# A change to a kernel

A Trainium2 kernel in raw Bass. Each change is traced through the code before it is run; then its result is given, and at the end why.

## The inputs

From the reference program:

~~~python
D_MODEL = 1024
BATCH = 1
SEQ = 256
DEPTH = 2
N_MIXERS = 2
N_META = 16
GRID_W = 64
NA_KH = 8
NA_KW = 16
NA_HEADS = 16
NA_HEAD_DIM = D_MODEL // NA_HEADS
DA_HEADS = 8
DA_HEAD_DIM = D_MODEL // (2 * DA_HEADS)
T5_BUCKETS = 32
T5_MAX_DIST = 128
Q_BLOCK = 128
D_FF = int(math.ceil(8 * D_MODEL / 3 / 128)) * 128
FFN_RES = 0.5
RMS_EPS = 1e-6
N_A_LAYERS = (DEPTH + 1) // 2
N_B_LAYERS = DEPTH // 2
DEPTH_2 = 1
MIX_WIDTH = D_MODEL
ATT_HEADS = 8
ATT_HEAD_DIM = 64
ATT_W = ATT_HEADS * ATT_HEAD_DIM
ROPE_DIM = ATT_HEAD_DIM // 4
ROPE_THETA = 500000.0
MOBA_BLOCK = 256
MOBA_TOPK = 3
Q_BLOCK_2 = 64
MLSTM_HEADS = 4
MLSTM_QK_DIM = 64
MLSTM_V_DIM = 128
ML_QK_W = MLSTM_HEADS * MLSTM_QK_DIM
ML_V_W = MLSTM_HEADS * MLSTM_V_DIM
MLSTM_CHUNK = 64
D_FF_2 = 4 * D_MODEL
EPS = 1e-6
IN_SPLITS = (ATT_W, ATT_W, ATT_W, ML_QK_W, ML_QK_W, ML_V_W, ML_V_W, MLSTM_HEADS, MLSTM_HEADS)
IN_WIDTH = 3 * ATT_W + 2 * ML_QK_W + 2 * ML_V_W + 2 * MLSTM_HEADS
_drawn_inputs = setup_inputs
def setup_inputs(seed=0):
    out = dict(first_inputs(seed))
    for name, value in second_inputs(seed + 1).items():
        if name != "x":
            out[name + "_2"] = value
    return out
def setup_inputs(seed=0):
    import zlib
    import numpy as np
    out = dict(_drawn_inputs(seed))
    spreads = {}
    factors = {'da_subln_g': 3.53,
     'g_mix_pre_2': 3.539,
     'b_igate_2': 64.0,
     'g_mlstm_out_2': 74.02,
     'g_mix_post_2': 16.738,
     'g_mlp_pre_2': 54.027,
     'g_mlp_post_2': 80.216}
    for name, (base, spread) in spreads.items():
        noise = np.random.default_rng([zlib.crc32(name.encode()), seed]).standard_normal(out[name].shape)
        drawn = base * np.exp(spread * noise) if base else spread * noise
        out[name] = __import__('jax').numpy.asarray(drawn.astype(out[name].dtype))
    for name, factor in factors.items():
        out[name] = (out[name] * factor).astype(out[name].dtype)
    return out
~~~

## The kernel

This version passes the check below. Parts that the changes do not touch are left out, as marked.

~~~python
import math
from contextlib import ExitStack
import numpy as np
import concourse.bass as bass
from concourse import mybir
ALU = mybir.AluOpType
ACT = mybir.ActivationFunctionType
AX_X = mybir.AxisListType.X
F32 = mybir.dt.float32
F32R = mybir.dt.float32r
I32 = mybir.dt.int32
P = 128
D = 1024
DC = D // P
NX = 256
NM = 16
NT = NX + NM
# ... lines 18 to 20 left out
EPS = 1e-6
# ... lines 22 to 35 left out
G_NA_BQKV = 96
G_NA_BO = 120
# ... lines 38 to 42 left out
G_SUBLN = 164
G_COLS = 165
SUBS = [
# ... lines 46 to 49 left out
NA, DA, MIX, MLP = 1, 4, 6, 7
# ... lines 51 to 60 left out
SPLIT_IN, SPLIT_HEADS = split_counts()
class Phase:
    def __init__(self, panel, group, panels, groups):
        self.p0, self.a0, self.panels, self.groups = panel, group, panels, groups
# ... lines 65 to 78 left out
PHASES = phases()
# ... lines 80 to 88 left out
    ph = PHASES[phase_index]
# ... lines 90 to 93 left out
def program(nc, A, out):
    with ExitStack() as ctx:
        def sem(name):
            return ctx.enter_context(nc.semaphore(name))
        start = (nc.sbuf_base + 63) // 64 * 64
        cursor = [start]
        def sb(name, shape, dt=F32, at=None):
            cur = cursor if at is None else at
            t = nc.alloc_sbuf_tensor_at(name, shape, dt, offset=cur[0])
            cur[0] += (4 * int(np.prod(shape[1:])) + 63) // 64 * 64
            return t
# ... lines 105 to 109 left out
        x_hi = sb("x_hi", [P, DC, NT], F32R)
        x_lo_at = cursor[0]
        x_lo = sb("x_lo", [P, DC, NT], F32R)
        y_at = cursor[0]
        y = sb("y", [P, DC, NT])
# ... lines 115 to 117 left out
        sq = sb("sq", [P, 2, 2, NT])
        sq_sum = sb("sq_sum", [P, 2, NT])
        rstd = sb("rstd", [P, 2, NT])
        sd = sb("sd", [P, NT])
        floor = sb("floor", [P, NT])
# ... lines 123 to 128 stand in the diff
        row_recip = sb("row_recip", [P, 32])
        neg_max = sb("neg_max", [P, 32])
# ... lines 131 to 138 left out
        end = bias_at + 32 * NT * 4
        assert end <= nc.sbuf_usable_end, (end, nc.sbuf_usable_end)
# ... lines 141 to 161 left out
        assert c[0] <= z_at + 8 * NT * 4
        c = [region + 2 * (FF2 // P) * NX * 4]
        out_rows = sb("out_rows", [P, 2, D], F32, c)
        scaled_rows = sb("scaled_rows", [P, 2, D], F32, c)
        assert c[0] <= end
        c = [y_at]
        gain_wide = sb("gain_wide", [P, D], F32, c)
        assert c[0] <= z_at
        c = [sq_at]
        squares = sb("squares", [P, 512], F32, c)
        c = [y_at]
        onehot = sb("onehot", [32, 2 * NT - 1 - NM], F32, c)
        table = sb("table", [32, 8], F32, c)
        rpb_in = sb("rpb_in", [16, BAND_ROWS, BAND_W], F32, c)
# ... lines 176 to 184 stand in the diff
        v_meta = sb("v_meta", [P, D], F32, c)
        after_values = c[0]
        o_meta = sb("o_meta", [NM, D], F32, c)
# ... lines 188 to 190 left out
        assert c[0] <= bias_at
# ... lines 192 to 194 left out
        assert c[0] <= bias_at
        c = [y_at]
        o_rows = sb("o_rows", [P, 2, D], F32, c)
        c = [y_at]
# ... lines 199 to 242 left out
        aux = ctx.enter_context(nc.psum_tensor("aux", [P, 4, 512], F32))
        acc_flat = acc[:, :, :, :].rearrange("p a b n -> p (a b) n")
        ps_sum = aux[:, 2, :]
        ps_post = aux[:, 2, :]
# ... lines 247 to 255 left out
        acc_free = sem("acc_free")
        x_hi_ready = sem("x_hi_ready")
        x_ready = sem("x_ready")
        h_ready = sem("h_ready")
        half_done = sem("half_done")
        h_scaled = sem("h_scaled")
        sq_ready = sem("sq_ready")
        sq_added = sem("sq_added")
# ... lines 264 to 269 stand in the diff
        silu_ready = sem("silu_ready")
        hidf_ready = sem("hidf_ready")
# ... lines 272 to 296 left out
        floor_ready = sem("floor_ready")
# ... lines 298 to 358 left out
        def source(phase_index, i, j):
            k, second = divmod(phase_index, 2)
            k0, nk = parts_of(phase_index)[j]
            if k in (NA, DA, MIX):
                first = {NA: A["na_w_qkv"][0], DA: A["da_w_qkv"][0], MIX: A["w_in_2"][0]}[k]
                last = {NA: A["na_w_o"][0], DA: A["da_w_o"][0], MIX: A["w_out_2"][0]}[k]
# ... lines 365 to 409 left out
            return aux[:, (c + 2) % 4, 0:NX]
        def additions(event):
# ... lines 412 to 417 stand in the diff
            shared = True if n % 2 == 0 else n // 2 in SHARED_OUT
            if shared and isinstance(i, int) and (i, j) == (0, 2):
# ... lines 420 to 428 left out
        def _(sp):
            def load(phase_index, i, j):
# ... lines 431 to 434 left out
                wait(sp, panel_used, p - 3)
# ... lines 436 to 438 left out
            sp.dma_start(meta_rows[:, :], A["meta_tokens"]).then_inc(in_full, 16)
# ... lines 440 to 442 left out
            def tables_out():
                sp.wait_ge(bands_turned, 1)
                sp.dma_start(band_dram, bands[:, :]).then_inc(band_full, 16)
                sp.wait_ge(line_copied, 2)
                sp.dma_start(line_dram, line[:, :]).then_inc(line_full, 16)
# ... lines 448 to 454 left out
            def da_bias_in(hd):
                sp.dma_start(da_bias[:, hd, :, NM:NT],
                             bass.AP(line_dram.tensor, hd * reach, [[1, P], [P, 2], [1, NX]])).then_inc(da_bias_full, 16)
                sp.dma_start(da_bias[:, hd, :, 0:NM],
                             bass.AP(line_dram.tensor, hd * reach + NX, [[1, P], [P, 2], [1, NM]]))\
                    .then_inc(da_bias_full, 16)
            def value_blocks_in():
                sp.wait_ge(blocks_zeroed, 1)
                sp.wait_ge(mixers[NA]["vm_copied"], 1)
                for hd in range(16):
                    g, b = divmod(hd, 8)
                    sp.dma_start(v_blocks[NM * b:NM * b + NM, g, 64 * b:64 * b + 64], v_meta[0:NM, 64 * hd:64 * hd + 64])\
                        .then_inc(blocks_full, 16)
            def between(n, panel):
                if n == 1:
                    if panel < 8:
                        diagonals_in(panel + 8)
# ... lines 472 to 482 stand in the diff
                                     (tail[:, :, :], rows(A["w_in_2"][0])[:, :, 3072:3080])):
                        sp.dma_start(dst, src).then_inc(mix_full, 16)
            for n, ph in enumerate(PHASES):
# ... lines 486 to 492 stand in the diff
                    for j in range(8):
                        load(n, j // 4, j % 4)
                    for i in range(2, 5):
# ... lines 496 to 499 left out
                        if i == 2:
                            tables_out()
                            sp.wait_ge(band_full, 16)
                            for t in range(2):
                                sp.dma_start(na_bias[:, :, t, 0:NM],
# ... lines 505 to 521 left out
            for t in range(2):
                for b in range(2):
                    sp.wait_ge(out_copied, 2 * t + b + 1)
                    sp.dma_start(out[0, P * t:P * t + P, 512 * b:512 * b + 512], out_rows[:, t, 512 * b:512 * b + 512])\
                        .then_inc(out_full, 16)
            sp.wait_ge(out_full, 64)
        @block.tensor
        def _(pe):
# ... lines 530 to 538 left out
            def panel(n, i, j, free, o, chunks, first, last, rhs_hi, rhs_lo, wait_rhs, halfway=None, at=4, inside=None):
                p = i * 4 + (PHASES[n].p0 + j)
                pe.wait_ge(w_lo_ready, p + 1)
                if free is not None:
                    wait(pe, acc_free, free)
# ... lines 544 to 552 left out
            def last_panel(k_, free, chunks, only, rhs_hi, rhs_lo):
                n = 2 * k_ + 1
# ... lines 555 to 557 left out
                if free is not None:
                    pe.wait_ge(acc_free, free)
                for m in range(2):
                    for q, k in enumerate(chunks):
                        w = slice(q * CW + m * P, q * CW + m * P + P)
                        mm = product(out_bank(k_, 1)[:, m, 0:tokens], w_hi[:, p % SLOTS, w], w_lo[:, p % SLOTS, w], rhs_hi[:, k, :],
                                     rhs_lo[:, k, :], only and q == 0, q == len(chunks) - 1)
                    mm.then_inc(panel_used if m else half_done, 1)
                sum_rest(k_, tokens)
# ... lines 567 to 575 stand in the diff
                        in_pieces = n % 2 == 0 and j == 1 and n // 2 - 1 not in (NA, DA, MIX)
                        if in_pieces and k % 2 == 0:
# ... lines 578 to 581 left out
                        if k == 0:
                            if not in_pieces:
                                pe.wait_ge(w_lo_ready, ph.p0 + j + 1)
                            pe.wait_ge(acc_free, ph.a0 - 1 + (1 if n == 2 * NA + 2 else j))
                            if n == 2 * DA + 1:
                                pe.wait_ge(mixers[DA]["evicted"], 14)
                        for m in range(2):
                            w = slice(k * CW + m * P, k * CW + m * P + P)
# ... lines 590 to 595 stand in the diff
                            w = slice(k * CW + m * P, k * CW + m * P + P)
                            mm = nc.tensor.matmul(banks(n, 0, j)[:, m, 0:tokens], w_hi[:, (ph.p0 + j) % SLOTS, w],
                                                  x_lo[:, k, 0:tokens], start=False, stop=k == DC - 1)
                        if k == DC - 1:
                            mm.then_inc(panel_used, 1)
            def opening_panel():
                for part, xs, ready in ((w_hi, x_hi, x_hi_ready), (w_hi, x_lo, x_ready), (w_lo, x_hi, None)):
                    if part is w_lo:
                        pe.wait_ge(w_lo_ready, 1)
                    for k in range(DC):
                        if ready is not None:
                            pe.wait_ge(ready, k + 1)
                        if ready is x_hi_ready and k == 0:
# ... lines 609 to 616 left out
            def table_lines():
                pe.wait_ge(tab_full, 32)
                pe.wait_ge(sd_ready, 1)
# ... lines 620 to 622 left out
            def fourth_panel(k_, tokens):
# ... lines 624 to 626 left out
                for m, bank in enumerate((aux[:, 3, :], acc[:, 1, 1, :])):
                    if m == 1:
                        pe.wait_ge(acc_free, ph.a0 + 2)
# ... lines 630 to 634 left out
            def ready_heads(k_):
                def ready(k):
                    pe.wait_ge(x_ready, SPLIT_HEADS[k_] + k + 1)
# ... lines 638 to 739 left out
            def down_rows(units_before):
                ph = PHASES[2 * MLP + 1]
                for p in range(ph.panels):
                    slot = (ph.p0 + p) % SLOTS
                    last = p == ph.panels - 1
                    pe.wait_ge(w_lo_ready, ph.p0 + p + 1)
                    pe.wait_ge(hid_ready, units_before + p + 1)
                    if last:
                        pe.wait_ge(acc_free, ph.a0)
                        pe.wait_ge(h_scaled, 4 * MLP)
# ... lines 750 to 762 left out
            def sum_all(k_, tokens):
                pe.wait_ge(in_summed, k_ + 1)
                wait(pe, sd_ready, 2 * k_)
                wait(pe, floor_ready, k_)
                nc.tensor.matmul(ps_sum[:, 0:tokens], ones[:, :], sq_sum[:, 0, 0:tokens], start=True, stop=True)\
                    .then_inc(sum_ready, 1)
# ... lines 769 to 782 stand in the diff
            def turn_values(k, b):
                s = mixers[k]
# ... lines 785 to 790 left out
                for c in (2 * b, 2 * b + 1):
# ... lines 792 to 796 left out
                    else:
                        pe.wait_ge(acc_free, ph.a0 + place + 1)
                    if b == 3 and c % 2 == 0:
                        pe.wait_ge(sd_ready, 2 * k + 1)
# ... lines 801 to 812 left out
            def mix_queries_turn(q):
                if q == 4:
                    pe.wait_ge(mixers[MIX]["v_copied"], 2)
                    pe.wait_ge(acc_free, PHASES[2 * MIX].a0 + 9)
                    rotate_chunk(0, aux[:, 0, 0:NX])
                    rotate_chunk(1, aux[:, 1, 0:NX])
            def mix_keys_turn(q):
                if q == 4:
                    pe.wait_ge(rope_done, 2)
                    pe.wait_ge(acc_free, PHASES[2 * MIX].a0 + 11)
# ... lines 823 to 832 left out
            def mix_attention():
# ... lines 834 to 837 left out
                for step in range(n + 3):
                    if step < n:
                        q, kk, w, bias, v0, vw, nb, rest, o = units[step]
# ... lines 841 to 882 left out
                    if step >= 3:
# ... lines 884 to 886 left out
                        q, kk, w, bias, v0, vw, nb, rest, o = units[u]
# ... lines 888 to 983 left out
            def da_scores(step):
                for u in (2 * step, 2 * step + 1):
                    q, kk, bias = da_unit(u)
# ... lines 987 to 1166 left out
        def _(act):
            def high(n, i, j, piece=0, pieces=1):
                if isinstance(i, int):
                    n, local = next_panel(n, i * 4 + j)
# ... lines 1171 to 1180 left out
            def square(event, pair, src, tokens, bias=None):
                if pair == 0:
                    wait(act, sum_ready, event)
# ... lines 1184 to 1190 left out
                else:
                    nc.scalar.activation(dst[:, 0, :], src[:, 0, :], ACT.Square, bias=bias[0])
                    nc.scalar.activation(dst[:, 1, :], src[:, 1, :], ACT.Square, bias=bias[1]).then_inc(sq_ready, 1)
            def square_half(k, m):
# ... lines 1195 to 1201 left out
                bias = gains[:, G_NA_BO + 6 + m:G_NA_BO + 7 + m] if k == NA else 0.0
                nc.scalar.activation(sq[:, 1, m, 0:tokens], out_bank(k, 1)[:, m, 0:tokens], ACT.Square, bias=bias).then_inc(sq_ready, 1)
# ... lines 1204 to 1206 left out
                nc.scalar.activation(warm[:, 1:2], warm[:, 0:1], func).then_inc(table_loaded, 1)
                loads[0] += 1
# ... lines 1209 to 1219 stand in the diff
                    nc.scalar.activation(floor[:, 0:tokens], ps_sum[:, 0:tokens], ACT.Sqrt, bias=eps[:, 0:1], scale=1.0 / D)\
                        .then_inc(sd_ready, 1)
                else:
                    act.wait_ge(variance_ready, k)
# ... lines 1224 to 1230 stand in the diff
                tokens = SUBS[0][3]
                for c in range(DC):
# ... lines 1233 to 1238 left out
            def high_piece(n, piece):
# ... lines 1240 to 1245 left out
                nc.scalar.activation(w_hi[:, slot, w], raw[:, slot, w], ACT.Copy)\
                    .then_inc(hi_piece if piece < 3 else w_hi_ready, 1)
            def boundary(k):
                tokens = SUBS[k][4]
# ... lines 1250 to 1256 left out
                if in_pieces:
                    high_piece(n, 2)
# ... lines 1259 to 1268 stand in the diff
                if k + 1 not in (NA, DA, MIX, MLP):
                    load_table(ACT.Silu)
# ... lines 1271 to 1285 left out
            def output_steps(n, k):
                tokens = SUBS[k][4]
                groups_of = PHASES[n].panels // PHASES[n].groups
                last = PHASES[n].panels - 1
                def step(i, j):
                    local = 4 * i + j
                    if local == 1:
                        load_table(ACT.Sqrt)
                    if (local + 1) % groups_of == 0 and local < last and k < MLP:
                        g = local // groups_of
                        act.wait_ge(panel_used, PHASES[n].p0 + local + 1)
                        bias = [gains[:, b:b + 1] for b in range(G_NA_BO + 2 * g, G_NA_BO + 2 * g + 2)] if k == NA else None
# ... lines 1298 to 1307 left out
            def mix_attention():
# ... lines 1309 to 1311 left out
                for u in range(n + 2):
# ... lines 1313 to 1319 left out
                    if u < n:
# ... lines 1321 to 1323 left out
                        nc.scalar.activation(probs[:, u % 3, 0:w], logits[:, u % 2, 0:w], ACT.Exp, scale=-1.0,
                                             bias=neg_max[:, u:u + 1], accum_out=row_sums[:, u:u + 1])\
                            .then_inc(s["probs"], 1)
                    if u in (0, 3, 6, 9):
# ... lines 1328 to 1330 left out
                        nc.scalar.activation(ex[:, hd % 2, 0:NX], ex[:, hd % 2, 0:NX], ACT.Exp,
                                             bias=r_col[:, 0, hd:hd + 1])
                        nc.scalar.activation(ex[:, hd % 2, NX:3 * P], ex[:, hd % 2, NX:3 * P], ACT.Exp,
                                             bias=r_col[:, 1, hd:hd + 1]).then_inc(ml_exp, 1)
# ... lines 1335 to 1351 left out
            def na_exp(u):
# ... lines 1353 to 1356 left out
                    nc.scalar.activation(na_prob(u), logits[:, u % 2, :], ACT.Exp, scale=-1.0,
                                         bias=neg_max[:, u:u + 1], accum_out=row_sums[:, u:u + 1]).then_inc(s["probs"], 1)
            def da_exp(step):
                s = mixers[DA]
                for u in (2 * step, 2 * step + 1):
# ... lines 1362 to 1364 left out
                    nc.scalar.activation(da_probs[:, u % 4, :], logits[:, u % 2, :], ACT.Exp, scale=-1.0,
                                         bias=neg_max[:, u:u + 1], accum_out=row_sums[:, u:u + 1])\
                        .then_inc(s["probs"], 1)
            def da_attention():
                s = mixers[DA]
                def evict(idx):
# ... lines 1371 to 1374 left out
                    scale = row_recip[:, 2 * idx:2 * idx + 1]
                    nc.scalar.activation(squares[:, P * (idx % 8):P * (idx % 8) + P], da_bank(idx),
                                         ACT.Square, scale=scale, accum_out=stat[:, 0, idx:idx + 1]).then_inc(s["stats"], 1)
                    nc.scalar.activation(o_rows[:, t, P * hd:P * hd + P], da_bank(idx), ACT.Copy,
                                         scale=scale).then_inc(s["evicted"], 1)
                def deviations(first, last):
                    act.wait_ge(s["stats"], last)
                    nc.scalar.activation(stat[:, 1, first:last], stat[:, 0, first:last], ACT.Sqrt, bias=eps[:, 0:1],
                                         scale=1.0 / P).then_inc(s["sd"], 1)
                def head_high(c):
                    act.wait_ge(s["o_turned"], c + 1)
                    nc.scalar.activation(x_hi[:, c, 0:NX], head_bank(c), ACT.Copy,
                                         scale=gains[:, G_SUBLN:G_SUBLN + 1]).then_inc(x_hi_ready, 1)
# ... lines 1388 to 1468 left out
            for k in range(8):
# ... lines 1470 to 1472 left out
                if k in (NA, DA, MIX):
                    s = mixers[k]
                    def step(i, j):
# ... lines 1476 to 1494 left out
                        if k == NA:
                            a = i * 4 + (ph.a0 + j)
                            act.wait_ge(acc_free, a + 1)
                            for m in range(2):
                                col = (2 - i) * 8 + 2 * j + m
                                ins = nc.scalar.activation(
                                    proj[:, col, :], proj[:, col, :], ACT.Identity,
                                    bias=gains[:, G_NA_BQKV + col:G_NA_BQKV + col + 1])
# ... lines 1503 to 1549 left out
                else:
                    before = ffns.index(k) * FC // 2
                    def step(i, j):
# ... lines 1553 to 1558 left out
                        else:
                            act.wait_ge(hidf_ready, unit + 1)
                            nc.scalar.activation(hid_hi[:, bass.ds(i * 4 + (j // 2) * 2, 2), 0:tokens],
                                                 z[:, u, 1, :, 0:tokens], ACT.Copy).then_inc(hid_hi_ready, 1)
                    bodies(n, step)
                output_steps(n + 1, k)
            for t in range(2):
# ... lines 1566 to 1573 left out
                nc.scalar.activation(stat[:, 2, t:t + 1], stat[:, 0, 2 * t + 1:2 * t + 2], ACT.Sqrt,
                                     bias=stat[:, 1, t:t + 1], scale=1.0 / D).then_inc(row_sd, 1)
        @block.vector
        def _(dve):
            def low(n, i, j):
                if isinstance(i, int):
                    n, local = next_panel(n, i * 4 + j)
# ... lines 1581 to 1587 left out
            def reciprocal(k, tokens):
                dve.wait_ge(sd_ready, 2 * k + 1)
                nc.vector.reciprocal(rstd[:, 0, 0:tokens], floor[:, 0:tokens]).then_inc(rstd_ready, 1)
                dve.wait_ge(rstd_ready, max(2 * k, 1))
            def low_part(k, c):
                g0, _, _, tokens, _ = SUBS[k]
                dve.wait_ge(x_hi_ready, SPLIT_IN[k] + c + 1)
                nc.vector.scalar_tensor_tensor(
                    out=x_lo[:, c, 0:tokens], in0=h[:, c, 0:tokens], scalar=gains[:, g0 + c:g0 + c + 1],
                    in1=x_hi[:, c, 0:tokens].bitcast(F32), op0=ALU.mult, op1=ALU.subtract).then_inc(x_ready, 1)
            def add_squares(event, pair, tokens):
                dve.wait_ge(sq_ready, squares_before(event) + pair + 1)
                wait(dve, sq_added, additions(event) + pair - 1)
                nc.vector.tensor_tensor(sq_sum[:, :, 0:tokens], sq_sum[:, :, 0:tokens], sq[:, pair % 2, :, 0:tokens],
                                        ALU.add).then_inc(sq_added, 1)
            def add_halves(k, tokens):
                dve.wait_ge(sq_added, additions(2 * k) + 3)
                nc.vector.tensor_tensor(sq_sum[:, 0, 0:tokens], sq_sum[:, 0, 0:tokens], sq_sum[:, 1, 0:tokens],
                                        ALU.add).then_inc(in_summed, 1)
            def scaled_y(k, c, src, tokens):
                g1 = SUBS[k][1] + c
                if k == NA:
                    return nc.vector.tensor_scalar(y[:, c, 0:tokens], src, gains[:, G_NA_BO + c:G_NA_BO + c + 1],
                                                   gains[:, g1:g1 + 1], ALU.add, ALU.mult)
                return nc.vector.tensor_scalar(y[:, c, 0:tokens], src, gains[:, g1:g1 + 1], None, ALU.mult)
            def scale_h(k, c0, c1):
                tokens = SUBS[k][4]
                s = sd[:, 0:tokens].unsqueeze(1).broadcast_to([P, c1 - c0, tokens])
# ... lines 1616 to 1622 stand in the diff
                ph = PHASES[n]
                slot = (ph.p0 + 1) % SLOTS
# ... lines 1625 to 1631 left out
                    .then_inc(lo_piece if piece < 3 else w_lo_ready, 1)
            def post_sum(k):
# ... lines 1634 to 1641 stand in the diff
                if in_pieces:
                    post_sum(k)
                for m in range(2):
                    dve.wait_ge(sq_ready, squares_before(2 * k + 1) + 4 + m)
                    ins = scaled_y(k, 6 + m, out_bank(k, 1)[:, m, 0:tokens], tokens)
                    if in_pieces and m == 0:
# ... lines 1648 to 1673 stand in the diff
                for pair in range(1, 4):
                    add_squares(2 * k + 2, pair, SUBS[k + 1][3])
                add_halves(k + 1, SUBS[k + 1][3])
                low(2 * k + 2, 0, 3)
            def variance(k, tokens):
                dve.wait_ge(sum_ready, 2 * k + 1)
                dve.wait_ge(floor_ready, k)
                nc.vector.scalar_tensor_tensor(out=floor[:, 0:tokens], in0=ps_sum[:, 0:tokens], scalar=1.0 / D,
                                               in1=floor[:, 0:tokens], op0=ALU.mult, op1=ALU.add).then_inc(variance_ready, 1)
            def unscale_h(k, part):
                tokens = SUBS[k][3]
                if part == 0:
                    nc.vector.reciprocal(rstd[:, 1, 0:tokens], sd[:, 0:tokens]).then_inc(rstd_ready, 1)
                    return
                if part == 1:
                    dve.wait_ge(rstd_ready, 2 * k + 1)
                    dve.wait_ge(x_ready, SPLIT_IN[k] + 8)
# ... lines 1691 to 1717 left out
            def evacuate(n, i, j, tokens, dst, p, factor=None):
                dve.wait_ge(panel_used, p + 1)
                if n > 0 and isinstance(i, int) and (i, j) == (0, 3):
                    nc.vector.tensor_tensor(dst[:, 0, :], aux[:, 3, 0:tokens], rstd[:, 0, 0:tokens], ALU.mult)
                    nc.vector.tensor_tensor(dst[:, 1, :], acc[:, 1, 1, 0:tokens], rstd[:, 0, 0:tokens], ALU.mult)\
                        .then_inc(acc_free, 1)
# ... lines 1724 to 1730 left out
                ins.then_inc(acc_free, 1)
# ... lines 1732 to 1748 left out
            def output_steps(n, k):
# ... lines 1750 to 1752 left out
                last = ph.panels - 1
                def step(i, j):
                    local = 4 * i + j
                    if (local + 1) % groups_of == 0 and local < last and k < MLP:
                        g = local // groups_of
                        dve.wait_ge(sq_ready, squares_before(2 * k + 1) + g + 1)
                        if g == 2 and k in (NA, DA, MIX):
                            add_squares(2 * k + 1, 2, tokens)
                            dve.wait_ge(sq_added, additions(2 * k + 1) + 2)
                            nc.vector.tensor_tensor(sq_sum[:, 0, 0:tokens], sq_sum[:, 0, 0:tokens], sq_sum[:, 1, 0:tokens],
                                                    ALU.add).then_inc(sq_added, 1)
                        for m in range(2):
                            ins = scaled_y(k, 2 * g + m, (banks(n, 0, g) if k in SHARED_OUT else out_bank(k, g))[:, m, 0:tokens], tokens)
                        ins.then_inc(acc_free, 1)
                    if local <= last - 2 and (k not in SHARED_OUT or local > 0):
                        low(n, i, j + 2)
                    if local == last - 2 and k < MLP:
                        low(n, i, j + 3)
# ... lines 1771 to 1776 stand in the diff
                        unscale_h(k, local - 4)
                    if local == last and k < MLP:
                        residual(k)
                bodies(n, step)
            def mask_bias(g):
                dve.wait_ge(bias_full[g], 16 * 16)
                dve.wait_ge(mask_full, 16 * 3)
                for hd in range(4 * g, 4 * g + 4):
                    b = na_bias[:, hd, :, NM:NT].rearrange("p t (y x) -> p t y x", y=4)
                    nc.vector.tensor_tensor(b, b, na_mask[:, :].unsqueeze(1).unsqueeze(1).broadcast_to([P, 2, 4, GRID_W]),
                                            ALU.add).then_inc(masked, 2)
# ... lines 1788 to 1793 left out
            def mix_attention():
# ... lines 1795 to 1800 left out
                for u in range(n + 1):
                    if u < n:
                        q, kk, w, bias, v0, vw, nb, rest, o = units[u]
# ... lines 1804 to 1875 left out
            def low_half(half):
                n, local = next_panel(2 * MIX, 13)
# ... lines 1878 to 1904 left out
            def da_logits(u):
                s = mixers[DA]
                q, kk, bias = da_unit(u)
# ... lines 1908 to 1999 left out
            def mix_part(i, j):
                if (i, j) == (0, 2):
# ... lines 2002 to 2012 left out
                    c1 = 6.28125
                    c2 = 0.0019350051879882812
                    c3 = 2 * math.pi - c1 - c2
                    for nn, cc in enumerate((c1, c2, c3)):
                        nc.vector.scalar_tensor_tensor(out=angle[:, :], in0=turns[:, :], scalar=-cc, in1=angle[:, :],
                                                       op0=ALU.mult, op1=ALU.add).then_inc(rope_turns, 1)
# ... lines 2019 to 2025 left out
                    nc.vector.tensor_scalar(turns[:, :], turns[:, :], math.pi / 2, None, ALU.add).then_inc(rope_step, 1)
# ... lines 2027 to 2045 left out
                if (i, j) == (2, 1):
# ... lines 2047 to 2060 left out
                    nc.vector.tensor_tensor(gate[9][:, :], gate[5][:, :], gate[4][:, :], ALU.add).then_inc(gate_step, 1)
            def rope_chunk(c, bank, seen):
# ... lines 2063 to 2067 left out
                nc.vector.tensor_tensor(proj[:, c, 0:NX], cos_first[:, c // 4 * 2 + c % 4, :] if c % 4 < 2 else cosined[:, c, :], rotated[:, done % 2, :], ALU.add)\
                    .then_inc(rope_done, 1)
            nc.vector.memset(ones[:, :], 1.0).then_inc(const_ready, 1)
            nc.vector.memset(eps[:, 0:1], EPS)
# ... lines 2072 to 2077 stand in the diff
                    .then_inc(w_lo_ready, 1)
            dve.wait_ge(gains_turned, 1)
            nc.vector.tensor_copy(gains[:, :], aux[:, 3, 0:G_COLS]).then_inc(gains_ready, 1)
            dve.wait_ge(gains_ready, 1)
            for c in range(DC):
                dve.wait_ge(x_turned, c + 1)
                nc.vector.tensor_copy(h[:, c, :], aux[:, c % 3, 0:NT]).then_inc(h_ready, 1)
                if c >= 3:
                    low_part(0, c - 3)
            for c in range(DC - 3, DC):
                low_part(0, c)
            first_low(0)
            first_low(1)
            def constants():
# ... lines 2092 to 2106 left out
                for m in range(2):
                    nc.vector.tensor_tensor_reduce(
                        out=lam_in[:, 2 * m, :], in0=lam_in[:, 2 * m, :], in1=lam_in[:, 2 * m + 1, :], scale=1.0,
                        scalar=0.0, op0=ALU.mult, op1=ALU.add, accum_out=lam[:, m:m + 1]).then_inc(lam_step, 1)
                dve.wait_ge(gains_ready, 2)
            ffns = [0, 2, 3, 5]
            for k in range(8):
# ... lines 2114 to 2299 left out
                else:
                    before = ffns.index(k) * FC // 2
                    def step(i, j):
# ... lines 2303 to 2308 left out
                        if j % 2:
                            dve.wait_ge(silu_ready, unit + 1)
                            dve.wait_ge(acc_free, a + 1)
# ... lines 2312 to 2322 left out
            for t in range(2):
                for b in range(2):
                    q = 2 * t + b
                    half = slice(512 * b, 512 * b + 512)
                    if b == 1:
                        nc.vector.tensor_scalar(stat[:, 1, t:t + 1], stat[:, 0, 2 * t:2 * t + 1], 1.0 / D, EPS,
                                                ALU.mult, ALU.add).then_inc(row_bias, 1)
# ... lines 2330 to 2337 left out
                for b in range(2):
                    half = slice(512 * b, 512 * b + 512)
                    nc.vector.scalar_tensor_tensor(out=out_rows[:, t, half], in0=scaled_rows[:, t, half],
                                                   scalar=stat[:, 3, t:t + 1], in1=acc_flat[:, 2 * t + b, :],
                                                   op0=ALU.mult, op1=ALU.add).then_inc(out_copied, 1)
        @block.gpsimd
        def _(pool):
            def add_squares(event, tokens, alone):
                for pair in range(1, 3 if alone else 2):
                    pool.wait_ge(sq_ready, squares_before(event) + pair + 1)
                    wait(pool, sq_added, additions(event) + pair - 1)
                    nc.gpsimd.tensor_tensor(sq_sum[:, :, 0:tokens], sq_sum[:, :, 0:tokens],
                                            sq[:, pair % 2, :, 0:tokens], ALU.add).then_inc(sq_added, 1)
                if not alone:
                    return
# ... lines 2353 to 2358 stand in the diff
                    nc.gpsimd.memset(v_blocks[:, :, :], 0.0).then_inc(blocks_zeroed, 1)
                if k == NA:
# ... lines 2361 to 2365 left out
                if k == DA:
                    pool.wait_ge(sum_ready, 2 * DA)
# ... lines 2368 to 2377 left out
                if k == MIX:
# ... lines 2379 to 2389 left out
                    for c in cos_order:
                        if c in (0, 4):
                            pool.wait_ge(acc_free, PHASES[2 * k].a0 + (9 if c == 0 else 11))
                        if c == 2:
                            pool.wait_ge(panel_used, PHASES[2 * k].p0 + 12)
                        if c == 6:
                            pool.wait_ge(acc_free, PHASES[2 * k].a0 + 12)
                        dst = cos_first[:, c // 4 * 2 + c % 4, :] if c % 4 < 2 else cosined[:, c, :]
# ... lines 2398 to 2403 stand in the diff
    nf = np.maximum(n, 1).astype(np.float32)
    large = 8 + (np.log(nf / np.float32(8)) / np.float32(math.log(16)) * np.float32(8)).astype(np.int32)
# ... lines 2406 to 2437 left out
def kernel(**inputs):
# ... lines 2439 to 2444 left out
    A = {name: nc.dram_tensor(f"in_{name}", a.shape, mybir.dt.from_np(a.dtype), kind="ExternalInput").ap()
# ... lines 2446 to 2450 left out
~~~

## The check

Each version is built for the chip and then run in the instruction-level simulator with its race detector on. The run must end, and the outputs must be finite and agree with the reference within bounds. A version can fail by a data race, a semaphore race, a deadlock, NaN or inf, wrong values, a read of memory that it has not written, or a refusal by the build. The simulator fills memory that was never written with NaN and refuses most reads of bytes that still belong to an earlier tile. The race detector takes semaphore waits and drains, with what follows from them, as order. Queue order serves between TensorE's matmuls and transposes, except in the row-tile case below; on another engine it does not order a compute instruction's write after an earlier compute instruction's read, whatever the distance. It also counts as data races, when nothing orders them, two engines on one PSUM bank and 32-partition quadrant, reads included; two matmuls from different row tiles of one tiling mode into one bank and quadrant; and two Pool instructions in which different Q7 cores both read or both write the same 16 partitions, the cores being counted from each operand's start partition. A wait on an engine's compute instruction covers its earlier compute instructions. Most reads of SBUF or PSUM bytes last written under another tensor's name are refused, padding included.

## Change 1, to the kernel above

~~~diff
--- before.py
+++ after.py
@@ -123,6 +123,9 @@
         gains = sb("gains", [P, G_COLS])
         ident = sb("ident", [P, P])
         ones = sb("ones", [P, P])
+        means = sb("means", [P, P])
+        y_first = sb("y_first", [P, NT])
+        h_first = sb("h_first", [P, NT])
         eps = sb("eps", [P, 2])
         warm = sb("warm", [P, 2])
         row_sums = sb("row_sums", [P, 32])
@@ -176,9 +179,8 @@
         meta_in = sb("meta_in", [16, NM], F32, c)
         bands = sb("bands", [16, BANDS], F32, c)
         assert c[0] <= z_at
-        c = [end]
+        c = [y_at]
         line = sb("line", [8, 2 * NT - 1 - NM], F32, c)
-        assert c[0] <= nc.sbuf_usable_end
         c = [region]
         proj = sb("proj", [P, 24, NT], F32, c)
         v_rows = sb("v_rows", [P, 2, D], F32, c)
@@ -264,6 +266,8 @@
         in_summed = sem("in_summed")
         post_summed = sem("post_summed")
         sum_ready = sem("sum_ready")
+        first_scaled = sem("first_scaled")
+        first_added = sem("first_added")
         sd_ready = sem("sd_ready")
         rstd_ready = sem("rstd_ready")
         scaled_ready = sem("scaled_ready")
@@ -412,6 +416,8 @@
             return 3 * event
         def squares_before(event):
             return 9 * (event // 2) + 4 * (event % 2)
+        def h_before(k):
+            return DC + (DC - 1) * (k - 1)
         def pieces_before(k):
             return 3 * [0, 2, 3, 5].index(k)
         def banks(n, i, j):
@@ -472,11 +478,11 @@
                 if n == 5:
                     if panel == 0:
                         sp.wait_ge(line_full, 16)
-                        sp.wait_ge(h_ready, DC * (NA + 2))
+                        sp.wait_ge(h_ready, h_before(NA + 2))
                     if panel < 8:
                         da_bias_in(panel)
                 if n == 11 and panel == 0:
-                    sp.wait_ge(h_ready, DC * (DA + 2))
+                    sp.wait_ge(h_ready, h_before(DA + 2))
                     for dst, src in ((causal[:, :], A["causal"]), (causal_t[:, :], A["causal_t"]),
                                      (rotate[:, :], A["rotate"]), (pick[:, :], A["pick"]), (freq[:, :], A["freq"]),
                                      (pos_i[:, :], A["positions_2"][0].partition_broadcast(P)),
@@ -486,7 +492,8 @@
                 bodies = ph.panels // 4
                 first = 0
                 if n == 2 * MLP + 1:
-                    sp.wait_ge(h_ready, DC * (MIX + 2))
+                    sp.wait_ge(h_ready, h_before(MIX + 2))
+                    sp.wait_ge(first_added, MIX + 1)
                     sp.dma_start(gain_wide[:, :], A["vectors"][G_MLP_POST - 96:G_MLP_POST - 96 + DC, :]
                                  .rearrange("c p -> (c p)").partition_broadcast(P)).then_inc(gain_full, 16)
                 if n == 0:
@@ -567,9 +574,16 @@
             def first_panels(k_, tokens):
                 n = 2 * k_
                 ph = PHASES[n]
-                for k in range(DC):
+                for k in (0, 1):
+                    shared_high(n, SPLIT_IN[k_], tokens, k)
+                for k in (0, 1):
+                    shared_low(n, SPLIT_IN[k_], tokens, k)
+                for k in range(2, DC):
                     shared_chunk(n, SPLIT_IN[k_], tokens, k)
             def shared_chunk(n, base, tokens, k):
+                    shared_high(n, base, tokens, k)
+                    shared_low(n, base, tokens, k)
+            def shared_high(n, base, tokens, k):
                     ph = PHASES[n]
                     pe.wait_ge(x_hi_ready, base + k + 1)
                     for j in range(2):
@@ -590,6 +604,8 @@
                             for part in (w_hi, w_lo):
                                 nc.tensor.matmul(banks(n, 0, j)[:, m, 0:tokens], part[:, (ph.p0 + j) % SLOTS, w],
                                                  x_hi[:, k, 0:tokens], start=k == 0 and part is w_hi, stop=False)
+            def shared_low(n, base, tokens, k):
+                    ph = PHASES[n]
                     pe.wait_ge(x_ready, base + k + 1)
                     for j in range(2):
                         for m in range(2):
@@ -769,14 +785,14 @@
             def sum_rest(k_, tokens):
                 pe.wait_ge(post_summed, k_ + 1)
                 pe.wait_ge(sd_ready, 2 * k_ + 1)
-                nc.tensor.matmul(ps_post[:, 0:tokens], ones[:, :], sq_sum[:, 0, 0:tokens], start=True, stop=False)
+                nc.tensor.matmul(ps_post[:, 0:tokens], means[:, :], sq_sum[:, 0, 0:tokens], start=True, stop=False)
                 if k_ in SHARED_OUT:
                     pe.wait_ge(acc_free, PHASES[2 * k_ + 1].a0 + 3)
                 pe.wait_ge(sq_ready, squares_before(2 * k_ + 1) + 5)
-                nc.tensor.matmul(ps_post[:, 0:tokens], ones[:, :], sq[:, 1, 1, 0:tokens], start=False, stop=True)\
+                nc.tensor.matmul(ps_post[:, 0:tokens], means[:, :], sq[:, 1, 1, 0:tokens], start=False, stop=True)\
                     .then_inc(sum_ready, 1)
                 if k_ < MLP:
-                    keep_warm(aux[:, 0, :], 8)
+                    keep_warm(aux[:, 0, :], 4)
             def keep_warm(bank, count):
                 for _ in range(count):
                     nc.tensor.matmul(bank[:, 0:P], ones[:, :], ones[:, :], start=True, stop=True)
@@ -1209,11 +1225,8 @@
             def deviation(k, tokens):
                 act.wait_ge(sum_ready, 2 * k + 2)
                 act.wait_ge(rstd_ready, 2 * k + 1)
-                nc.scalar.activation(sd[:, 0:tokens], ps_post[:, 0:tokens], ACT.Sqrt, bias=eps[:, 0:1], scale=1.0 / D)\
-                    .then_inc(sd_ready, 1)
-                if k < MLP:
-                    nc.scalar.activation(floor[:, 0:tokens], ps_post[:, 0:tokens], ACT.Identity, bias=eps[:, 1:2],
-                                         scale=EPS / D).then_inc(floor_ready, 1)
+                nc.scalar.activation(sd[:, 0:tokens], ps_post[:, 0:tokens], ACT.Sqrt).then_inc(sd_ready, 1)
+                nc.scalar.activation(floor[:, 0:tokens], ps_post[:, 0:tokens], ACT.Copy, scale=EPS).then_inc(floor_ready, 1)
             def deviation_in(k, tokens):
                 if k == 0:
                     act.wait_ge(sum_ready, 1)
@@ -1224,7 +1237,7 @@
                     nc.scalar.activation(floor[:, 0:tokens], floor[:, 0:tokens], ACT.Sqrt).then_inc(sd_ready, 1)
             def high_part(k, c):
                 g0, _, _, tokens, _ = SUBS[k]
-                act.wait_ge(h_ready, DC * k + c + 1)
+                act.wait_ge(h_ready, c + 1 if k == 0 else h_before(k) + c)
                 nc.scalar.activation(x_hi[:, c, 0:tokens], h[:, c, 0:tokens], ACT.Copy,
                                      scale=gains[:, g0 + c:g0 + c + 1]).then_inc(x_hi_ready, 1)
             def split_first():
@@ -1259,10 +1272,11 @@
                 deviation(k, tokens)
                 if in_pieces:
                     high_piece(n, 3)
-                for c in range(DC):
+                for c in range(1, DC):
                     high_part(k + 1, c)
                     if c % 2:
                         high(n, 0, 2, c // 2, 4)
+                        act.wait_ge(first_added, k + 1)
                         square(n, c // 2, h[:, c - 1:c + 1, 0:tokens], tokens)
                 high(n, 0, 3)
                 deviation_in(k + 1, tokens)
@@ -1616,7 +1630,7 @@
                 nc.vector.tensor_tensor(h[:, c0:c1, 0:tokens], h[:, c0:c1, 0:tokens], s, ALU.mult).then_inc(scaled_ready, c1 - c0)
             def add_y(k, c0, c1):
                 tokens = SUBS[k][4]
-                dve.wait_ge(scaled_ready, DC * k + c1)
+                dve.wait_ge(scaled_ready, (DC - 1) * k + c1 - 1)
                 nc.vector.tensor_tensor(h[:, c0:c1, 0:tokens], h[:, c0:c1, 0:tokens], y[:, c0:c1, 0:tokens], ALU.add)\
                     .then_inc(h_ready, c1 - c0)
             def low_piece(n, piece):
@@ -1634,8 +1648,21 @@
                 tokens = SUBS[k][4]
                 dve.wait_ge(sq_ready, squares_before(2 * k + 1) + 4)
                 dve.wait_ge(sq_added, additions(2 * k + 1) + 3)
-                nc.vector.tensor_tensor(sq_sum[:, 0, 0:tokens], sq_sum[:, 0, 0:tokens], sq[:, 1, 0, 0:tokens],
-                                        ALU.add).then_inc(post_summed, 1)
+                nc.vector.scalar_tensor_tensor(out=sq_sum[:, 0, 0:tokens], in0=sq_sum[:, 0, 0:tokens], scalar=EPS * D / P,
+                                               in1=sq[:, 1, 0, 0:tokens], op0=ALU.add, op1=ALU.add).then_inc(post_summed, 1)
+            def first_gain(k):
+                tokens = SUBS[k][4]
+                g0 = SUBS[k + 1][0]
+                dve.wait_ge(acc_free, PHASES[2 * k + 1].a0 + 1)
+                nc.vector.tensor_scalar(y_first[:, 0:tokens], y[:, 0, 0:tokens], gains[:, g0:g0 + 1], None, ALU.mult)
+            def first_chunk(k, tokens):
+                g0 = SUBS[k + 1][0]
+                dve.wait_ge(sum_ready, 2 * k + 2)
+                nc.vector.scalar_tensor_tensor(out=h_first[:, 0:tokens], in0=ps_post[:, 0:tokens], scalar=0.5,
+                                               in1=h[:, 0, 0:tokens], op0=ALU.mult, op1=ALU.mult).then_inc(first_scaled, 1)
+                dve.wait_ge(first_scaled, k + 1)
+                nc.vector.scalar_tensor_tensor(out=x_hi[:, 0, 0:tokens], in0=h_first[:, 0:tokens], scalar=gains[:, g0:g0 + 1],
+                                               in1=y_first[:, 0:tokens], op0=ALU.mult, op1=ALU.add).then_inc(x_hi_ready, 1)
             def residual(k):
                 tokens = SUBS[k][4]
                 in_pieces = k not in (NA, DA, MIX)
@@ -1648,26 +1675,21 @@
                         low_piece(2 * k + 2, 0)
                         low_piece(2 * k + 2, 1)
                 ins.then_inc(acc_free, 1)
+                first_chunk(k, tokens)
                 dve.wait_ge(sd_ready, 2 * k + 2)
-                scale_h(k, 0, 1)
-                add_y(k, 0, 1)
                 scale_h(k, 1, 2)
                 add_y(k, 1, 2)
-                if k < MLP:
-                    low_part(k + 1, 0)
                 for q in range(1, 4):
                     scale_h(k, 2 * q, 2 * q + 2)
-                    if k < MLP and q > 1:
-                        low_part(k + 1, 2 * q - 2)
+                    if q == 1:
+                        dve.wait_ge(first_added, k + 1)
+                    low_part(k + 1, 2 * q - 2)
                     if q == 3:
                         dve.wait_ge(acc_free, PHASES[2 * k + 1].a0 + 4)
                     add_y(k, 2 * q, 2 * q + 2)
                     if in_pieces and q < 3:
                         low_piece(2 * k + 2, q + 1)
-                    if k < MLP:
-                        low_part(k + 1, 2 * q - 1)
-                if k == MLP:
-                    return
+                    low_part(k + 1, 2 * q - 1)
                 low_part(k + 1, 6)
                 low_part(k + 1, 7)
                 low(2 * k + 2, 0, 2)
@@ -1771,6 +1793,8 @@
                     if local == last - 1 and k in (NA, DA, MIX):
                         post_sum(k)
                         low(n, i, j + 3)
+                    if local == last - 1 and k < MLP:
+                        first_gain(k)
                     if k == 0 and local in (4, 6, 9, 11):
                         mask_bias((4, 6, 9, 11).index(local))
                     if k > 0 and k not in (NA, DA, MIX) and 4 <= local < 9:
@@ -2072,6 +2096,7 @@
             nc.vector.memset(eps[:, 1:2], EPS * EPS)
             nc.vector.memset(warm[:, 0:1], 1.0).then_inc(const_ready, 1)
             nc.vector.memset(bands[:, :], 0.0)
+            nc.vector.memset(means[:, :], 1.0 / D)
             def first_low(p):
                 dve.wait_ge(w_hi_ready, p + 1)
                 nc.vector.tensor_tensor(w_lo[:, p, :], raw[:, p, :], w_hi[:, p, :].bitcast(F32), ALU.subtract)\
@@ -2353,6 +2378,10 @@
                 pool.wait_ge(sq_added, additions(event) + 2)
                 nc.gpsimd.tensor_tensor(sq_sum[:, 0, 0:tokens], sq_sum[:, 0, 0:tokens], sq_sum[:, 1, 0:tokens],
                                         ALU.add).then_inc(sq_added, 1)
+            def add_first(k, tokens):
+                pool.wait_ge(first_scaled, k + 1)
+                nc.gpsimd.tensor_tensor(h[:, 0, 0:tokens], h_first[:, 0:tokens], y[:, 0, 0:tokens], ALU.add)\
+                    .then_inc(first_added, 1)
             for k in range(8):
                 if k == NA:
                     pool.wait_ge(sum_ready, 2)
@@ -2398,6 +2427,7 @@
                         nc.gpsimd.tensor_tensor(dst, proj[:, c, 0:NX], cosine[:, :], ALU.mult).then_inc(rope_cos, 1)
                 if k < MLP:
                     add_squares(2 * k + 1, SUBS[k][4], k not in (NA, DA, MIX))
+                    add_first(k, SUBS[k][4])
 def t5_buckets():
     rel = np.arange(-(NT - 1), NX)
     n = np.abs(rel)
~~~

### Trace

1. The diff in order.
 - New SBUF tensors `means` (512 B per partition), `y_first` and `h_first` (1088 B each).
 - `line` moves from `end` to `y_at`, and its space assert goes.
 - New semaphores `first_scaled` and `first_added`.
 - `h_before(k)` = 8 + 7(k-1) replaces `DC*k` in the SP waits and in `high_part`.
 - SP waits on `first_added` before `gain_wide`.
 - `shared_chunk` is split into `shared_high` and `shared_low`; chunks 0 and 1 are interleaved.
 - `sum_rest` multiplies by `means`; `keep_warm` runs 4 times.
 - `deviation` becomes a plain Sqrt and a Copy with scale EPS, both of `ps_post`.
 - `boundary` starts at chunk 1 and waits on `first_added`.
 - `add_y` counts 7 per sub.
 - `post_sum` adds `EPS * D / P`.
 - `first_gain` and `first_chunk` are new on VectorE, `residual` is reworked, and `add_first` is new on Pool.

2. Space. The tensors add 2688 B below `end`, while `line` frees 2112 B above it, a net 576 B. The total cannot be formed, because most allocations are left out. The assert `end <= nc.sbuf_usable_end` stays.

3. Counts of `h_ready`. The opening gives 8. Each residual gives 1 + 2 + 2 + 2 = 7. `high_part(1, 1)` waits for `h_before(1) + 1` = 9, met by `add_y(0, 1, 2)`; `high_part(1, 7)` waits for 15, met by the last `add_y`. SP at n == 5 waits for `h_before(3)` = 22 = 8 + 14. `scaled_ready`: for k = 0, c1 = 2 the wait is 1, and for c1 = 8 it is 7. These agree.

4. Can `x_hi_ready` be met by the wrong engine, now that VectorE supplies chunk 0 and ScalarE chunks 1 to 7? ScalarE's chunk 1 waits for `h_ready` from `add_y(k, 1, 2)`, which VectorE issues after `first_chunk`. A wait on an engine's compute instruction covers its earlier compute instructions, so chunk 0's increment comes first. Closed.

5. Does Pool's `h[:, 0]` reach its readers? `add_first` waits for `first_scaled` and increments `first_added`. VectorE waits for `first_added` at q == 1 before `low_part(k + 1, 0)`; ScalarE waits before `square`. Later `add_y` increments therefore also carry Pool's reads of `y[:, 0]`. Closed.

6. `y_first` is written without an increment. Its read follows `dve.wait_ge(first_scaled, k + 1)`, whose producer is a later VectorE instruction than `first_gain`, so the write is covered. `y[:, 0]` is covered in `first_gain` by `acc_free` at a0 + 1. `means` is memset before `post_sum`, and `sum_rest` waits for `post_summed`. Closed.

7. The epsilon arithmetic. `post_sum` adds EPS·1024/128 on each of 128 partitions; the matmul with 1/1024 sums that to EPS. So `ps_post` holds mean + EPS, `sd` is its root, and `floor` is EPS·(mean + EPS). This matches the old formulas.

8. Who reads the `ps_post` bank, `aux[:, 2, :]`? ScalarE in `deviation`: `act.wait_ge(sum_ready, 2 * k + 2)`, `act.wait_ge(rstd_ready, 2 * k + 1)`, then Sqrt and Copy of `ps_post`. VectorE in `first_chunk`: `dve.wait_ge(sum_ready, 2 * k + 2)`, then `in0=ps_post`. Both are released by the same matmul.

9. Does anything order the two? In one direction, VectorE would need `floor_ready` before its read; `dve.wait_ge(sd_ready, 2 * k + 2)` stands after `first_chunk`. In the other, ScalarE would need a count raised by `first_chunk` or later. `deviation` waits only for `rstd_ready` 2k + 1, raised by earlier reciprocals. `first_scaled` has only Pool and VectorE itself as waiters on printed lines, and `high_part` with its `h_ready` wait runs after `deviation`. Part of `boundary` is left out, but the two waits directly before the Sqrt give no order.

10. At k = 0: the second matmul of `sum_rest` raises `sum_ready` to 2; ScalarE starts Sqrt while VectorE starts the h_first instruction, on the same bank and all four quadrants. The Trainium skill's PSUM page states that ScalarE and VectorE reads of one bank and quadrant collide even when both are reads, and that colliding reads return wrong data. The check counts reads too. This is a bank conflict on the first residual.

11. The arithmetic of `first_chunk`. The other chunks compute h·sd + y with sd = sqrt(mean + EPS). Chunk 0 computes `scalar=0.5 ... op0=ALU.mult, op1=ALU.mult`, which is 0.5·(mean + EPS)·h. Is that a root? A multiply by 0.5 is not a power of 0.5; the two agree only at mean + EPS = 4. Chunk 0 of the residual stream would be scaled differently from chunks 1 to 7, giving finite wrong values.

12. `line` at `y_at` shares bytes with `onehot` and `y[:, 0:2]`. Against `onehot`, both have 527 columns at the same offset, so column-wise copies fall on columns already multiplied; the copies are left out. Against `y`: `sp.dma_start(line_dram, line[:, :])` completes on `line_full`, whose only printed wait is at n == 5. VectorE writes y in phase 1. Band completion is awaited after the line DMA is issued, but the band DMA was issued first, and its completion does not show completion of the `line` DMA behind it. This is a second likely race; an unseen wait could close it.

13. The split of `shared_chunk` keeps chunk 0's `start=True` first per bank and `stop` at k = 7; `x_ready` at base + 1 depends on PE only through work before `first_panels`. No cycle appears: `first_added` needs only `first_scaled` and Pool's preceding `add_squares`, and those feed `post_sum` already.

14. Ranking. The unordered ScalarE and VectorE reads of `aux[:, 2, :]` after one `sum_ready` are met at the first boundary, on every schedule. The `line` overlap is a possible earlier race of the same kind. The 0.5 multiply gives wrong values, but shows only when outputs are compared. The forecast is a data race, with the PSUM bank conflict as its firm ground.

Verdict before the run: it fails with a data race (chance of passing: 3 in 100).

### Result

The version failed with a data race.

~~~text
PsumBankConflict: PSUM bank conflict (core 0): Activation READ(aux) and the earlier DVE READ(aux) both use PSUM bank 6, partitions 0-31, and nothing orders them: the earlier instruction is DVE instruction #154 and engine Activation is only synchronized with DVE instructions through #149.
Prior Instruction I-11505 : DVE TensorScalarPtr wait:S[sum_ready]>=2 out=[dt.float32@h_first_67_set:[[272, 128], [1, 272]]] in=[dt.float32@aux_set+1024:[[2048, 128], [1, 272]], 0.5, dt.float32@h_52_set:[[2176, 128], [1, 272]]] op0=AluOpType.mult reverse0=False op1=AluOpType.mult reverse1=False apply_transpose=False is_tensor_scalar_addr=False is_scalar_tensor_tensor=True is_tensor_tensor_scan=False negate_second_output=False  update:S[first_scaled]++1
Current Instruction I-9865 : ACT Activation wait:S[rstd_ready]>=1 out=[dt.float32@sd_60_set:[[272, 128], [1, 272]]] in=[dt.float32@aux_set+1024:[[2048, 128], [1, 272]], 0, 1, 0] func=ActivationFunctionType.Sqrt  update:S[sd_ready]++1
~~~

## Trying a fix

Steps 8 to 10 found this: DVE #154 reads `aux` bank 6 after `sum_ready` 2 while the Sqrt reads it, synchronized only through #149. Chunk 0 should take `sd` after `sd_ready`, which also cures step 11's scale. Step 12's overlap needs a `line_full` wait.

~~~diff
--- before.py
+++ after.py
@@ -508,4 +508,5 @@
                             tables_out()
                             sp.wait_ge(band_full, 16)
+                            sp.wait_ge(line_full, 16)
                             for t in range(2):
                                 sp.dma_start(na_bias[:, :, t, 0:NM],
@@ -1658,7 +1659,7 @@
             def first_chunk(k, tokens):
                 g0 = SUBS[k + 1][0]
-                dve.wait_ge(sum_ready, 2 * k + 2)
-                nc.vector.scalar_tensor_tensor(out=h_first[:, 0:tokens], in0=ps_post[:, 0:tokens], scalar=0.5,
-                                               in1=h[:, 0, 0:tokens], op0=ALU.mult, op1=ALU.mult).then_inc(first_scaled, 1)
+                dve.wait_ge(sd_ready, 2 * k + 2)
+                nc.vector.tensor_tensor(h_first[:, 0:tokens], h[:, 0, 0:tokens], sd[:, 0:tokens], ALU.mult)\
+                    .then_inc(first_scaled, 1)
                 dve.wait_ge(first_scaled, k + 1)
                 nc.vector.scalar_tensor_tensor(out=x_hi[:, 0, 0:tokens], in0=h_first[:, 0:tokens], scalar=gains[:, g0:g0 + 1],
~~~

VectorE no longer reads `ps_post`, and `sd` is the root that chunks 1 to 7 use, so bank 6 and the values agree. The count of `first_scaled` and the SBUF total stay. SP waits for its own `line` DMA before loading the panels of phase 1, so y is written later, without a cycle. The remaining risk lies in left-out lines: the copies of `line` over `onehot`, and the Pool's place in the new handoff. Chance of passing: 77 in 100.

The patched version passed the check.

The pass confirms the cure for the bank conflict: VectorE now reads `sd`, and chunk 0 gets the root. It gives up chunk 0's start from `ps_post` beside ScalarE's Sqrt. "Step 12's overlap needs a `line_full` wait" is unproven: that wait rests on left-out lines, and it may only add order, holding SP until the `line` DMA lands. The patched version was not run on a chip.

## Why change 1 failed

The deciding rule, on the Trainium skill's PSUM page and in the check, is that two engines may not touch one bank and 32-partition quadrant unordered, reads included. Before the change, VectorE took `sd` from SBUF in `residual`, and `variance` reads the bank only after `dve.wait_ge(floor_ready, k)`.

A chip would be harmed where the reads overlap: that page measured such reads raising `PSUM_COLLISION`, mostly with wrong data. This kernel was not run on a chip.

The trace in hindsight. The forecast was right, and steps 8 to 10 decided it.

Step 12's "This is a second likely race" is not borne out by the failing run. The failing run had the overlap without the added `line_full` wait, and VectorE's writes of y in phase 1 came before the bank conflict in `residual`, yet it reported the bank conflict alone; the patched version has the wait, so its pass does not show whether the wait was needed. The step rested on left-out copies and on `line_full` waits that may lie in left-out lines.

Step 11's arithmetic recounts: 0.5·v equals the root of v, for positive v, only at 4. The failing run reported the bank conflict and no comparison of the outputs, so it does not show the effect, and the patched version does not have that fault.

Recounted and right: 2688 less 2112 is 576; `h_ready` 9, 15 and 22; `scaled_ready` 1 and 7.

To carry over. When a change lets a second engine read a PSUM result directly instead of a copy in SBUF, look for order between that read and every access by another engine to that bank and quadrant; a shared producer's semaphore releases both at once.
